# A change to a kernel

A Trainium2 kernel in raw Bass. Each change is traced through the code before it is run; then its result is given, and at the end why.

## The inputs

From the reference program:

~~~python
D_MODEL = 1024
BATCH = 1
SEQ = 256
DEPTH = 1
DEC_BATCH = 8
DEC_SEQ = 8
PAST_LEN = 1024
PAGE_SIZE = 128
GLA_HEADS = 4
GLA_DK = D_MODEL // 2 // GLA_HEADS
GLA_DV = D_MODEL // GLA_HEADS
GLA_LOWRANK = 16
GLA_GATE_NORM = 16.0
GLA_CHUNK = 16
MOBA_HEADS = 8
MOBA_HD = 64
MOBA_BLOCK = 256
MOBA_TOPK = 3
MOBA_QCHUNK = 16
ROPE_THETA = 10000.0
N_EXPERTS = 32
TOP_K = 4
D_FF = D_MODEL
SWIGLU_LIMIT = 7.0
SWIGLU_ALPHA = 1.702
MOE_BLOCK = 128
EPS = 1e-6
GLA_KW = GLA_HEADS * GLA_DK
GLA_VW = GLA_HEADS * GLA_DV
MOBA_W = MOBA_HEADS * MOBA_HD
IN_SPLITS = (GLA_KW, GLA_KW, GLA_VW, GLA_VW, GLA_LOWRANK, MOBA_W, MOBA_W, MOBA_W, D_MODEL, D_MODEL)
IN_WIDTH = 2 * GLA_KW + 2 * GLA_VW + GLA_LOWRANK + 3 * MOBA_W + 2 * D_MODEL
kernel_name = 'hybrid_gla_moba_moe_decode_step'
_drawn_inputs = setup_inputs
def setup_inputs(seed: int = 0) -> dict:
    key = jax.random.key(seed)
    ks = jax.random.split(key, 32)
    n_pages = PAST_LEN // PAGE_SIZE
    n_used = DEC_BATCH * n_pages
    n_pool = n_used + (n_used + 3) // 4
    def nrm(k, shape, scale):
        return jax.random.normal(k, shape, jnp.float32) * scale
    D = D_MODEL
    return {
        'x_prompt': nrm(ks[0], (BATCH, SEQ, D), 1.0),
        'x_sample': nrm(ks[1], (DEC_BATCH, DEC_SEQ, D), 1.0),
        'cache_k': nrm(ks[2], (DEPTH, n_pool, PAGE_SIZE, MOBA_HEADS, MOBA_HD), 1.0),
        'cache_v': nrm(ks[3], (DEPTH, n_pool, PAGE_SIZE, MOBA_HEADS, MOBA_HD), 1.0),
        'state_gla': nrm(ks[4], (DEPTH, DEC_BATCH, GLA_HEADS, GLA_DK, GLA_DV), 1.0),
        'page_table': jax.random.permutation(ks[5], n_pool)[:n_used].reshape(DEC_BATCH, n_pages).astype(jnp.int32),
        'c_prompt': nrm(ks[6], (BATCH, D), 1.0),
        'c_sample': nrm(ks[7], (DEC_BATCH, D), 1.0),
        'w_ada': nrm(ks[8], (DEPTH, D, 6 * D), D ** -0.5),
        'b_ada': nrm(ks[9], (DEPTH, 6 * D), 0.01),
        'g_norm1': 1.0 + nrm(ks[10], (DEPTH, D), 0.02),
        'w_in': nrm(ks[11], (DEPTH, D, IN_WIDTH), D ** -0.5),
        'w_gla_a2': nrm(ks[12], (DEPTH, GLA_LOWRANK, GLA_KW), GLA_LOWRANK ** -0.5),
        'b_gla_a2': nrm(ks[13], (DEPTH, GLA_KW), 0.1),
        'g_gla_head': 1.0 + nrm(ks[14], (DEPTH, GLA_DV), 0.02),
        'w_proj_gla': nrm(ks[15], (DEPTH, GLA_VW, D), GLA_VW ** -0.5),
        'w_proj_moba': nrm(ks[16], (DEPTH, MOBA_W, D), MOBA_W ** -0.5),
        'w_out': nrm(ks[17], (DEPTH, D, D), D ** -0.5),
        'g_norm2': 1.0 + nrm(ks[18], (DEPTH, D), 0.02),
        'w_router': nrm(ks[19], (DEPTH, D, N_EXPERTS), D ** -0.5),
        'b_router': nrm(ks[20], (DEPTH, N_EXPERTS), 0.01),
        'w_gate_up': nrm(ks[21], (DEPTH, N_EXPERTS, D, 2 * D_FF), D ** -0.5),
        'b_gate_up': nrm(ks[22], (DEPTH, N_EXPERTS, 2 * D_FF), 0.01),
        'w_down': nrm(ks[23], (DEPTH, N_EXPERTS, D_FF, D), D_FF ** -0.5),
        'b_down': nrm(ks[24], (DEPTH, N_EXPERTS, D), 0.01),
        'g_final': 1.0 + nrm(ks[25], (D,), 0.02),
    }
def setup_inputs(seed=0):
    import zlib
    import numpy as np
    out = dict(_drawn_inputs(seed))
    spreads = {}
    factors = {'g_norm1': 2.721,
     'g_gla_head': 3.607,
     'b_gate_up': 38.225,
     'b_down': 55.177,
     'g_final': 7.639,
     'g_norm2': 3.526,
     'b_router': 6.247}
    for name, (base, spread) in spreads.items():
        noise = np.random.default_rng([zlib.crc32(name.encode()), seed]).standard_normal(out[name].shape)
        drawn = base * np.exp(spread * noise) if base else spread * noise
        out[name] = __import__('jax').numpy.asarray(drawn.astype(out[name].dtype))
    for name, factor in factors.items():
        out[name] = (out[name] * factor).astype(out[name].dtype)
    return out
~~~

## The kernel

This version passes the check below. Parts that the changes do not touch are left out, as marked.

~~~python
from contextlib import ExitStack
import concourse.bass as bass
from concourse import mybir
F32 = mybir.dt.float32
I32 = mybir.dt.int32
U32 = mybir.dt.uint32
ACT = mybir.ActivationFunctionType
ALU = mybir.AluOpType
AX = mybir.AxisListType.X
P = 128
D = 1024
KD = D // P
NP_TOK, NB, LS = 256, 8, 8
NS_TOK = NB * LS
T = NP_TOK + NS_TOK
TILES = ((0, 128), (128, 128), (256, 64))
GH, DK, DV = 4, 128, 256
CH = 16
DELTAS = [4 * (j % 2) + 2 * (j // 2) + i for i in range(2) for j in range(4)]
DELTA_BANKS = (0, 1, 2, 7)
MH, HD = 8, 64
# ... lines 22 to 31 left out
BT = 64
# ... lines 33 to 38 left out
SLOT = 4096
RING = 6
PRE = 4
# ... lines 42 to 46 left out
for _name, _n in (("ident", 128), ("ones", 128), ("gla_p", 512), ("gla_s", 64), ("rows_s", 2),
                  ("causal", 384), ("own", 512), ("cos", 96), ("sin", 96), ("before", 128), ("iota", 64), ("stack", 32), ("erow", 1),
                  ("tri", 16), ("scan", 320), ("tokno", 12), ("half", 1)):
# ... lines 50 to 52 left out
def constants():
# ... lines 54 to 60 left out
    for j, w in enumerate(LEVELS):
# ... lines 62 to 69 left out
    half = HD // 2
    inv = (np.float32(1.0) / (np.float32(10000.0) ** (np.arange(half, dtype=np.float32) / np.float32(half)))).astype(np.float32)
    for t, (t0, n) in enumerate(TILES):
        pos = np.arange(t0, t0 + P) if t < 2 else PAGE * NPAGES + np.arange(P) % LS
        ang = (pos.astype(np.float32)[:, None] * inv[None, :]).astype(np.float32)
        c["cos"][:, half * t:half * t + half] = np.cos(ang)
        c["sin"][:, half * t:half * t + half] = np.sin(ang)
# ... lines 77 to 87 left out
    c["half"][64:] = 1
    return np.ascontiguousarray(np.concatenate([c[n] for n in CST], axis=1))
class Steps:
    def __init__(self, engine, sem):
        self.engine, self.sem, self.fixed, self.local, self.loop, self.per = engine, sem, 0, 0, None, 0
    def link(self, ins):
        ins.then_inc(self.sem, 1)
        self.local += 1
        done = self.fixed + self.local
        self.engine.wait_ge(self.sem, done if self.loop is None else self.loop * self.per + done)
# ... lines 98 to 102 left out
def decoder_layer(nc, x_prompt, x_sample, cache_k, cache_v, state_gla, page_table, c_prompt, c_sample,
# ... lines 104 to 106 left out
    with ExitStack() as ctx:
        def sb(name, shape, dt=F32):
            return ctx.enter_context(nc.sbuf_tensor(name, shape, dt))
        def sem(name):
            return ctx.enter_context(nc.semaphore(name))
        ring = sb("ring", [P, RING, SLOT])
        mem = sb("mem", [P, NMEM])
        late = ring[:, PRE:RING, :].rearrange("p a b -> p (a b)")
        def part(base, at, *dims):
            n = 1
            for d in dims:
                n *= d
            v = base[:, at:at + n]
            if len(dims) == 2:
                v = v.rearrange("p (a b) -> p a b", b=dims[1])
            if len(dims) == 3:
                v = v.rearrange("p (a b c) -> p a b c", b=dims[1], c=dims[2])
            return v
# ... lines 125 to 131 left out
        hT = part(mem, o + 2560, KD, T)
        grT = part(mem, o + 5120, KD, T)
        sq = grT
        v_tok = part(mem, o + 7680, 3, D)
        x_tok = v_tok
        aux = part(mem, o + 5120, KD, 512)
        oTm = part(mem, o + 9472, PAIRS, T)
        h2_tok = v_tok
# ... lines 140 to 146 left out
        state = part(mem, g0, GH, DV)
# ... lines 148 to 150 left out
        k128 = part(late, 5120, GH, NP_TOK)
        k_tok = part(late, 6144, 2, GH * DK)
        raw = part(mem, g0 + 3072, MH * HD)
        km = part(mem, g0 + 3072, 2, 2, DK)
        qm = part(late, 5120, 2, 8, 32)
        att_s = part(late, 5632, 2, P)
# ... lines 157 to 172 left out
        gaT = part(late, 7488, T)
# ... lines 174 to 180 left out
        colD = part(mem, small + 120, 16)
        eps = part(mem, small + 136, 1)
        eqT = part(late, 0, GH, T)
        ekT = part(late, 1280, GH, T)
        e0T = part(late, 2560, GH, T)
# ... lines 186 to 191 stand in the diff
        rstd = part(late, 6400, T)
        late_cst = CST["causal"][0]
        scT = part(mem, late_cst, KD, 32)
        mod_sb = part(mem, late_cst + 256, 512)
        ks_tok = [part(late, 7168, DK), part(late, 7296, DK), part(late, 5888, DK), part(late, 6016, DK)]
        vraw = part(late, 6976, P)
        att = part(late, 7488, 2, P)
        edec = part(late, 7744, GH, 24)
        tmp = part(late, 7840, 320)
        e32 = part(late, 8096, GH, 8)
        e64 = part(late, 8128, GH, 4)
        e128 = part(late, 8144, GH, 2)
# ... lines 204 to 251 left out
        rinv = part(mem, r0 + 2095, 3)
        topi = sb("topi", [P, 3, 8], U32)
        tok_f = sb("tok_f", [P, NCOL])
        eid = sb("eid", [P, NX + 1], I32)
        ptab = sb("ptab", [P, NB * NPAGES], I32)
# ... lines 257 to 263 stand in the diff
        vecT_ps, vecT_sb, c_exp, c_silu, cT_ps, cT_sb = (sem(n) for n in ("vecT_ps", "vecT_sb", "c_exp", "c_silu", "cT_ps", "cT_sb"))
        xT_ps, xT_sb, sq_sb, ss_ps = (sem(n) for n in ("xT_ps", "xT_sb", "sq_sb", "ss_ps"))
        ada_ps, mod_rows, modT_ps, mod_done = (sem(n) for n in ("ada_ps", "mod_rows", "modT_ps", "mod_done"))
        hp_sb, h_done, hs_done, rms_sb = sem("hp_sb"), sem("h_done"), sem("hs_done"), sem("rms_sb")
        fm_ps, fm_sb, gr_sb, tm_ps, tm_sb = (sem(n) for n in ("fm_ps", "fm_sb", "gr_sb", "tm_ps", "tm_sb"))
        gla_d, gla_a, q128_sb = sem("gla_d"), sem("gla_a"), sem("q128_sb")
        kt_ps, kt_sb, km_sb, qm_sb, att_ps, att_sb, d_ps, s_new, o_part = (
            sem(n) for n in ("kt_ps", "kt_sb", "km_sb", "qm_sb", "att_ps", "att_sb", "d_ps", "s_new", "o_part"))
        o_sq, o_norm, ot_ps, ot_sb = (sem(n) for n in ("o_sq", "o_norm", "ot_ps", "ot_sb"))
        ms_ps, ms_max, ms_exp, mt_ps, mt_sb, mo_ps, mo_sb, mot_ps, mot_sb = (
            sem(n) for n in ("ms_ps", "ms_max", "ms_exp", "mt_ps", "mt_sb", "mo_ps", "mo_sb", "mot_ps", "mot_sb"))
        q_sb, kt2_ps, kt2_sb, cs_ps, cs_max, cs_exp, cp_ps, cp_a, cp_d, co_ps, co_sb, cot_ps, cot_sb = (
            sem(n) for n in ("q_sb", "kt2_ps", "kt2_sb", "cs_ps", "cs_max", "cs_exp", "cp_ps", "cp_a", "cp_d",
                             "co_ps", "co_sb", "cot_ps", "cot_sb"))
        pj_ps, pj_sb, sq2_sb, ss2_ps, rt_ps, h2t_ps, h2t_sb = (
            sem(n) for n in ("pj_ps", "pj_sb", "sq2_sb", "ss2_ps", "rt_ps", "h2t_ps", "h2t_sb"))
        lgf_ps, lgf_sb, picked, rank_ps, hot_sb, pair_sb, slots_ps, g_max, g_exp, route_done = (
            sem(n) for n in ("lgf_ps", "lgf_sb", "picked", "rank_ps", "hot_sb", "pair_sb", "slots_ps", "g_max", "g_exp",
                             "route_done"))
        v_land = [sem("v_land0"), sem("v_land1")]
        bias_in = sem("bias_in")
        xg_ps, xg_sb, xe_ps, xe_sb, glu_sb, sig_sb, act_sb, at_ps, at_sb, y_sb = (
            sem(n) for n in ("xg_ps", "xg_sb", "xe_ps", "xe_sb", "glu_sb", "sig_sb", "act_sb", "at_ps", "at_sb", "y_sb"))
        dve_moe, zero_sb, gfin_in, gate_x_sb, gall_ps, slots_sb = (
            sem(n) for n in ("dve_moe", "zero_sb", "gfin_in", "gate_x_sb", "gall_ps", "slots_sb"))
        spread_sb, comb_ps, gated_sb, sum_sb, last_ps, last_sb = (
            sem(n) for n in ("spread_sb", "comb_ps", "gated_sb", "sum_sb", "last_ps", "last_sb"))
        x3_sb, rms3_sb, rinv_sb, out_sb = ([sem(f"{w}{t}") for t in range(3)] for w in ("x3_sb", "rms3_sb", "rinv_sb", "out_sb"))
        turns, aux_in = sem("turns"), sem("aux_in")
        k_out, v_out, gs_out, y_stored = (sem(n) for n in ("k_out", "v_out", "gs_out", "y_stored"))
        N_ADA = [[0, 1, 2, 3], [7, 9, 11, 13], [15, 17, 19, 20]]
        N_GQ, N_GK, N_TM, N_GR = 4, 5, (6, 8, 10, 12, 14), (16, 18)
        N_S0, N_BA, N_CACHE, N_PROJ = 21, 23, 27, 43
# ... lines 297 to 299 left out
        for c, c0 in enumerate((C_GV, C_GV + 512, C_MQ, C_MK, C_MV)):
            w2d[N_TM[c]] = (w_in2, c0)
        for c in range(2):
            w2d[N_GR[c]], w2d[N_BA + c], w2d[N_BA + 2 + c] = (w_in2, C_GR + 512 * c), (w_in2, C_BA + 512 * c), (w_in2, C_BB + 512 * c)
# ... lines 304 to 306 left out
        landed, total = {}, [0] * PRE
        for n in range(N_PRE):
# ... lines 309 to 311 left out
            total[n % PRE] += 16 * (NPAGES if pages else 1)
            landed[n] = total[n % PRE]
        land0 = total + [0, 0]
        used = {}
        for n, (g, q) in ada_of.items():
            used[n] = (ada_ps, 4 * g + q + 1)
        for j in range(4):
            used[N_BA + j] = (fm_ps, 33 + 4 * j)
        used[N_GQ], used[N_GK] = (fm_ps, 5), (fm_ps, 9)
        for c in range(5):
# ... lines 322 to 328 stand in the diff
            used[N_PROJ + j] = (pj_ps, jobs)
        def item(n):
            return ring[:, n % PRE, :].rearrange("p (a b) -> p a b", b=512)
        def wait_item(eng, n):
            eng.wait_ge(land[n % PRE], landed[n])
# ... lines 334 to 337 left out
        def _(sp):
# ... lines 339 to 342 left out
            for vec, at, n in ((b_ada, V_BADA, 48), (g_norm1, V_G1, 8), (g_norm2, V_G2, 8), (b_gla_a2, V_BA2, 4), (g_gla_head, V_GH, 2)):
                sp.dma_start(vraw[at:at + n, :], vec[0].rearrange("(a b) -> a b", b=P)).then_inc(vec_in, 16)
# ... lines 345 to 351 left out
            def load(n):
                if n >= PRE:
                    sp.wait_ge(*used[n - PRE])
                if n in w2d:
                    w, c0 = w2d[n]
                    sp.dma_start(item(n), w[:, c0:c0 + 512].rearrange("(k p) n -> p k n", p=P)).then_inc(land[n % PRE], 16)
                elif n in ada_of:
                    g, q = ada_of[n]
                    sp.dma_start(ring[:, n % PRE, :].rearrange("p (k n) -> p k n", k=2),
                                 w_ada[0, 2 * P * q:2 * P * (q + 1), 2048 * g:2048 * (g + 1)].rearrange("(k p) n -> p k n", p=P)).then_inc(land[n % PRE], 16)
                elif n in (N_S0, N_S0 + 1):
                    b = 4 * (n - N_S0)
                    sp.dma_start(ring[:, n % PRE, :].rearrange("p (b n) -> p b n", n=DV),
                                 state_gla[0, b:b + 4].rearrange("b h k v -> k (b h) v")).then_inc(land[n % PRE], 16)
                else:
                    sp.dma_start(ring[:, n % PRE, :].rearrange("p (k n) -> p k n", n=D),
                                 w_proj_moba[0].rearrange("(k p) n -> p k n", p=P)).then_inc(land[n % PRE], 16)
            for n in range(N_S0 - 1):
# ... lines 370 to 373 left out
            load(N_S0 - 1)
# ... lines 375 to 377 left out
            for n in range(N_S0, N_S0 + PRE):
                load(n)
            sp.wait_ge(modT_ps, 3)
            sp.dma_start(cst[:, late_cst:late_cst + 896], consts[:, late_cst:late_cst + 896]).then_inc(cst2_in, 16)
            sp.wait_ge(s_new, 2 * GH)
            sp.dma_start(gla_prompt[0, 0].rearrange("h k v -> k h v"), state).then_inc(gs_out, 16)
            for half in range(2):
# ... lines 385 to 392 stand in the diff
            sp.dma_start(aux, w_proj_gla[0][:, 0:512].rearrange("(k p) n -> p k n", p=P)).then_inc(aux_in, 16)
            sp.wait_ge(pt_in, 16)
            def key_pages(b, par):
                n = N_CACHE + 2 * par
                for j in range(NPAGES):
                    page = sp.value_load(ptab[0:1, bass.ds(b * NPAGES + j, 1)], min_val=0, max_val=cache_k.shape[1] - 1)
                    sp.dma_start(item(n)[:, j, :], k_pages[bass.ds(page, 1)].rearrange("o s n -> s (o n)")).then_inc(land[n % PRE], 16)
            for b in range(2):
                sp.wait_ge(*used[N_CACHE + 2 * b - PRE])
# ... lines 402 to 410 left out
            def expert_slot(e, s):
                if s < PRE:
                    sp.dma_start(ring[:, s, :],
                                 w_gate_up[0, bass.ds(e, 1), 2 * P * s:2 * P * (s + 1), :].rearrange("o (p k) n -> p (o k n)", p=P)).then_inc(land[s], 16)
                else:
                    k = s - PRE
                    sp.dma_start(ring[:, s, :],
                                 w_down[0, bass.ds(e, 1), 4 * P * k:4 * P * (k + 1), :].rearrange("o (p k) n -> p (o k n)", p=P)).then_inc(land[s], 16)
            for n in range(N_PRE - PRE, N_PRE):
                sp.wait_ge(*used[n])
                expert_slot(0, n % PRE)
            sp.wait_ge(cot_sb, NB + 1)
            sp.dma_start(gfin, g_final.rearrange("(o d) -> o d", o=1).to_broadcast([P, D])).then_inc(gfin_in, 16)
            sp.wait_ge(pj_sb, 24)
            for half in range(2):
                sp.dma_start(b_gu[32 * half:32 * half + 32, :], b_gate_up[0, :, 1024 * half:1024 * half + 1024]).then_inc(bias_in, 16)
            sp.wait_ge(zero_sb, 1)
            for half in range(2):
                sp.dma_start(y_out[1][64 * half:64 * half + NE, :], b_down[0, :, 512 * half:512 * half + 512]).then_inc(bias_in, 16)
            sp.wait_ge(hs_done, 2)
            sp.wait_ge(h_done, 2 * KD)
            expert_slot(0, PRE)
            expert_slot(0, PRE + 1)
# ... lines 434 to 455 left out
                out = y_prompt[0, t0:t0 + n, :] if t < 2 else y_sample.rearrange("b l d -> (b l) d")
                sp.dma_start(out, x_res[0:n, t, :]).then_inc(y_stored, 16)
            sp.wait_ge(gfin_in, 16)
            sp.wait_ge(y_stored, 48)
# ... lines 460 to 466 stand in the diff
            def tr(out, in_, n=P):
                return nc.tensor.transpose(out, in_, ident[0:n, 0:n])
            pe.wait_ge(cst_in, 32)
            pe.wait_ge(vec_in, 80)
            tr(ps[:, 0, 0:NVEC], vraw[0:NVEC, :], NVEC).then_inc(vecT_ps, 1)
            pe.wait_ge(x_in_s, 32)
            for k in range(KD):
                if k >= 3:
                    pe.wait_ge(xT_sb, k - 2)
                for t, (t0, n) in enumerate(TILES):
# ... lines 477 to 486 left out
            def ada(g, q):
# ... lines 488 to 492 left out
                w = ring[:, N_ADA[g][q] % PRE, :].rearrange("p (k n) -> p k n", k=2)
# ... lines 494 to 506 left out
            def fm_free(n):
                if n >= 3:
                    pe.wait_ge(fm_sb, n - 2)
                    if 13 <= n - 3 < 21:
                        pe.wait_ge(gr_sb, n - 15)
            def fm(n, w, M=P):
                fm_free(n)
                for k in range(KD):
                    if n == 0:
                        pe.wait_ge(h_done, k + 1)
                    last = mm(ps[0:M, n % 3, 0:T], w[:, k, :], hT[:, k, :], start=k == 0, stop=k == KD - 1)
                last.then_inc(fm_ps, 1)
            def fm_item(n0, it):
                wait_item(pe, it)
                for m in range(4):
                    fm(n0 + m, item(it)[:, :, m * P:(m + 1) * P])
# ... lines 523 to 527 left out
            pe.wait_ge(fm_sb, 1)
            for h in range(GH):
                fm_free(9 + h)
                mm(ps[:, (9 + h) % 3, 0:T], wa2[0:16, h * DK:(h + 1) * DK], gaT[0:16, :], start=True, stop=True).then_inc(fm_ps, 1)
            for c in range(5):
                wait_item(pe, N_TM[c])
                for t, (t0, n) in enumerate(TILES):
                    if 3 * c + t >= 3:
                        pe.wait_ge(tm_sb, 3 * c + t - 2)
                    for k in range(KD):
                        if t < 2:
                            last = mm(ps[0:n, 3 + t, :], hT[:, k, t0:t0 + n], item(N_TM[c])[:, k, :], start=k == 0, stop=k == KD - 1)
                            continue
                        for f in range(2):
                            last = mm(ps[64 * f:64 * f + 64, 5, 0:256], hT[:, k, t0:t0 + n], item(N_TM[c])[:, k, 256 * f:256 * f + 256],
# ... lines 543 to 555 left out
            for j in range(8):
                which, p = divmod(j, 4)
                fm_free(21 + j)
                for t, (t0, n) in enumerate(TILES):
                    last = tr(ps[:, (21 + j) % 3, t0:t0 + n], rot[0:n, which, t, p * P:(p + 1) * P], n)
                last.then_inc(fm_ps, 1)
            ada_rows(2)
            pe.wait_ge(fm_sb, 29)
# ... lines 564 to 566 left out
            for t, (t0, n) in enumerate(TILES):
# ... lines 568 to 574 left out
            def att_scores(u):
# ... lines 576 to 579 left out
                for j, (kk, qq) in enumerate(((ekT, eqT), (elT, e0T), (k32, q32), (k64, q64))):
                    last = mm(ps[:, 4, j * P:(j + 1) * P], kk[:, h, cols], qq[:, h, cols], start=True, stop=True)
                last.then_inc(att_ps, 1)
            def o_and_delta(u):
                t, h = divmod(u, GH)
                values = v_tok[:, t, h * DV:(h + 1) * DV]
# ... lines 586 to 588 left out
                if t:
                    pe.wait_ge(s_new, h + 1)
                    pe.wait_ge(q128_sb, 1)
                    mm(ps[:, 5 + u % 2, 0:DV], q128[:, h, P:2 * P], state[:, h, :], start=True, stop=False)
                mm(ps[:, 5 + u % 2, 0:DV], att[:, u % 2, :], values, start=t == 0, stop=True).then_inc(o_part, 1)
                pe.wait_ge(kt_sb, 1)
                if u >= 2:
                    pe.wait_ge(s_new, u - 1)
                mm(ps[:, u % 2, 0:DV], k_tok[:, t, h * DK:(h + 1) * DK], values, start=True, stop=True).then_inc(d_ps, 1)
# ... lines 598 to 620 left out
            def sample_out(h):
                u = 2 * GH + h
                pe.wait_ge(att_sb, u + 1)
                pe.wait_ge(qm_sb, h + 1)
                pe.wait_ge(o_norm, u - 1)
                for j in range(4):
                    mm(ps[32 * j:32 * j + 32, 5 + u % 2, 0:DV], att_s[:, u % 2, 32 * j:32 * j + 32], v_tok[:, 2, h * DV:(h + 1) * DV],
                       start=True, stop=False)
                for a in range(2):
                    for j in range(4):
                        c = 2 * j + a
# ... lines 632 to 666 stand in the diff
                    pe.wait_ge(ms_max, h - 1)
                bank = 2 + h % 2
                mm(ps[:, bank, 0:128], mqT[q0:q0 + HD, p, 0:128], mkT[q0:q0 + HD, p, 0:128], start=True, stop=True)
                mm(ps[:, bank, 128:384], mqT[q0:q0 + HD, p, 128:256], mkT[q0:q0 + HD, p, 0:256], start=True, stop=True).then_inc(ms_ps, 1)
            def prompt_probs(h):
# ... lines 672 to 677 left out
            def prompt_values(h):
                pe.wait_ge(mt_sb, h + 1)
                if h >= 2:
                    pe.wait_ge(mo_sb, h - 1)
                bank, hs = 6 + h % 2, slice(h * HD, (h + 1) * HD)
                mm(ps[:, bank, 0:HD], ptp[:, h % 2, 0:P], mv_tok[:, 0, hs], start=True, stop=True)
# ... lines 684 to 694 stand in the diff
            for p in range(PAIRS):
                for t in range(2):
                    last = tr(ps[:, 4 + p // 2, (p % 2) * 256 + t * P:(p % 2) * 256 + (t + 1) * P], om_tok[:, t, p * P:(p + 1) * P])
            last.then_inc(mot_ps, 1)
            pe.wait_ge(mot_sb, 2)
            pe.wait_ge(fm_sb, 45)
# ... lines 701 to 704 left out
            def cache_keys(b, half, par):
                nk = N_CACHE + 2 * par
                pe.wait_ge(land[nk % PRE], half * (16 * NPAGES) + landed[nk])
                for jj in range(2 * PAIRS):
# ... lines 709 to 711 left out
                    for q in range(4):
                        last = tr(ps[:, jj % 3, q * P:(q + 1) * P], item(nk)[:, 4 * f + q, p * P:(p + 1) * P])
# ... lines 714 to 730 left out
            def cache_values(b, half, par):
                nv = N_CACHE + 2 * par + 1
                pe.wait_ge(v_land[par], (half + 1) * (16 * NPAGES))
                for j in range(NPAGES + 1):
                    for p in range(PAIRS):
                        if j < NPAGES:
                            last = mm(ps[32 * p:32 * p + 32, 7, 0:P], pts[:, j, 32 * p:32 * p + 32], item(nv)[:, j, p * P:(p + 1) * P],
# ... lines 738 to 750 left out
            def turn_steps(n, k0, k1):
                if k0 == 0:
                    pe.wait_ge(aux_in, 16)
                    if n:
                        pe.wait_ge(pj_sb, n)
                for k in range(k0, k1):
                    last = mm(ps[:, 3, 0:T], aux[:, k, n * P:n * P + P], oTg[:, k, :], start=k == 0, stop=k == KD - 1)
                if k1 == KD:
                    last.then_inc(pj_ps, 1)
            def project(n):
                which, m = divmod(n, KD)
                it = N_PROJ + (0 if which == 0 else 1 if which == 1 else 2 + m // 4)
                wait_item(pe, it)
                pe.wait_ge(pj_sb, n - 3)
                if n == 16:
                    pe.wait_ge(pj_sb, 16)
                kc = PAIRS if which == 1 else KD
                w = ring[:, it % PRE, :].rearrange("p (k n) -> p k n", k=kc)
                src = (oTg, oTm, hT)[which]
                bank = ps[:, n % 4, 0:T]
                c0 = m * P if which == 1 else (m % 4) * P
                for k in range(kc):
                    last = mm(bank, w[:, k, c0:c0 + P], src[:, k, :], start=k == 0, stop=k == kc - 1)
# ... lines 774 to 779 left out
            def cache_turn(b, half, par):
                cache_scores(b)
                probs_copied(b)
                cache_keys(b + 1, half + par, 1 - par)
                pe.wait_ge(cot_sb, b)
                cache_values(b - 1, half + par - 1, 1 - par)
# ... lines 786 to 796 left out
            pe.wait_ge(pj_sb, 7)
# ... lines 798 to 812 left out
            for a in range(2):
                for j in range(4):
                    pe.wait_ge(h_done, KD + 4 * a + j + 1)
                    last = mm(ps[32 * j:32 * j + 32, 5, 0:T], w_rt[:, 4 * a + j, :], hT[:, 4 * a + j, :], start=a == 0, stop=a == 1)
            last.then_inc(lgf_ps, 1)
            pe.wait_ge(lgf_sb, 1)
            for t, (t0, n) in enumerate(TILES):
                last = mm(ps[0:n, 6, NE * t:NE * t + NE], lg_f[:, t0:t0 + n], const("stack"), start=True, stop=True)
            last.then_inc(rt_ps, 1)
            for t, (t0, n) in enumerate(TILES):
                for f in range(2):
                    if 2 * t + f >= 4:
                        pe.wait_ge(h2t_sb, 2 * t + f - 3)
                    for q in range(4):
                        last = tr(ps[0:n, (2 * t + f) % 4, q * P:(q + 1) * P], hT[:, 4 * f + q, t0:t0 + n])
# ... lines 828 to 837 left out
            def gather(par, n):
                pe.wait_ge(hot_sb, n + 1)
                for t, (_, rows) in enumerate(TILES):
                    for f in range(2):
                        last = mm(ps[64 * f:64 * f + 64, 0, :], hot[par][0:rows, t, :], h2_tok[0:rows, t, 512 * f:512 * f + 512],
# ... lines 843 to 850 left out
            def gate_up_bias(par):
                for q in range(4):
                    rows = slice(32 * (q // 2), 32 * (q // 2) + 32)
                    mm(ps[64 * (q % 2):64 * (q % 2) + 64, 2 + q // 2, :], sel_e[rows, par:par + 1].to_broadcast([32, BT]),
                       b_gu[rows, 512 * (q % 2):512 * (q % 2) + 512], start=True, stop=False)
            def gate_up(n, weights):
                pe.wait_ge(xe_sb, n + 1)
                for s in range(PRE):
                    pe.wait_ge(land[s], weights + land0[s])
                    w = ring[:, s, :].rearrange("p (k n) -> p k n", k=2)
# ... lines 861 to 870 left out
            def down(n, weights, copied):
                pe.wait_ge(xg_sb, copied)
                pe.wait_ge(at_sb, n + 1)
                for s in range(2):
                    pe.wait_ge(land[PRE + s], weights)
                    w = ring[:, PRE + s, :].rearrange("p (k n) -> p k n", k=4)
# ... lines 877 to 881 left out
            def combine(par, t, bank, done):
                t0, n = TILES[t]
                for f in range(2):
                    rows = slice(64 * f, 64 * f + 64)
                    last = mm(ps[0:n, bank + f, :], spread[par][rows, t0:t0 + n], y_out[par][rows, :], start=True, stop=True)
# ... lines 887 to 915 left out
            for t, (t0, n) in enumerate(TILES):
# ... lines 917 to 919 left out
            for i in range(10):
                if i > 1:
                    pe.wait_ge(h2t_sb, i + 5)
                for q in range(4):
                    m, bank, cols = 4 * (i % 2) + q, 4 + i % 2, slice(q * P, (q + 1) * P)
                    if i < 2:
                        last = mm(ps[:, bank, cols], modT[:, 5, m, 0:1].to_broadcast([P, P]), ident, start=True, stop=True)
                    elif i < 4:
                        last = mm(ps[0:NS_TOK, bank, cols], gate_x[:, m, :], ident, start=True, stop=True)
                    else:
                        t0, n = TILES[(i - 4) // 2]
                        last = tr(ps[0:n, bank, cols], xT[:, m, t0:t0 + n])
# ... lines 932 to 988 left out
        def _(act):
# ... lines 990 to 999 left out
            def shifted(shift, before):
                for k in range(KD):
                    act.wait_ge(hp_sb, before + k + 1)
                    a.activation(hT[:, k, 0:NP_TOK], hT[:, k, 0:NP_TOK], ACT.Identity, bias=modT[:, shift, k, 0:1]).then_inc(h_done, 1)
            shifted(0, 0)
            for n in range(13):
                act.wait_ge(fm_ps, n + 1)
                bank = ps[:, n % 3, 0:T]
                if n == 0:
                    a.copy(gaT[0:16, :], bank[0:16, :]).then_inc(fm_sb, 1)
                elif n < 5:
                    a.copy(gqT[:, n - 1, :], bank).then_inc(fm_sb, 1)
                elif n < 9:
                    a.copy(gkT[:, n - 5, :], bank).then_inc(fm_sb, 1)
                else:
                    h = n - 9
                    a.activation(elT[:, h, :], bank, ACT.Identity, bias=vT[:, V_BA2 + h:V_BA2 + h + 1]).then_inc(fm_sb, 1)
# ... lines 1017 to 1027 left out
            for n in range(13, 21):
                act.wait_ge(fm_ps, n + 1)
                a.activation(grT[:, n - 13, :], ps[:, n % 3, 0:T], ACT.Sigmoid).then_inc(fm_sb, 1)
            for n in range(21, 29):
                act.wait_ge(fm_ps, n + 1)
                which, p = divmod(n - 21, 4)
                a.copy((mqT, mkT)[which][:, p, :], ps[:, n % 3, 0:T]).then_inc(fm_sb, 1)
            act.wait_ge(kt_ps, 1)
            a.copy(k_tok[:, 0, :], ps[:, 2, :])
            a.copy(k_tok[:, 1, :], ps[:, 7, :])
# ... lines 1038 to 1043 stand in the diff
                    u = GH * t + h
                    act.wait_ge(o_part, u + 1)
                    if u >= 2:
                        act.wait_ge(o_norm, u - 1)
# ... lines 1048 to 1059 stand in the diff
                    act.wait_ge(mo_sb, h - 1)
                e = pexp[:, h % 2, :]
                x = pin[:, h % 2, :]
                for t, (c0, c1) in enumerate(((0, P), (P, 3 * P))):
# ... lines 1064 to 1070 stand in the diff
                a.copy(ptp[:, h % 2, :], ps[:, 4 + h % 2, 0:384]).then_inc(mt_sb, 1)
            act.wait_ge(mot_ps, 1)
            for f in range(2):
                a.copy(oTm[:, 2 * f:2 * f + 2, 0:NP_TOK], ps[:, 4 + f, :].rearrange("p (a b) -> p a b", b=NP_TOK)).then_inc(mot_sb, 1)
            def cache_keys(b):
# ... lines 1076 to 1105 left out
            for t, (t0, n) in enumerate(TILES):
# ... lines 1107 to 1114 left out
            def sigmoid(n):
                act.wait_ge(glu_sb, n + 1)
                a.activation(sig, glu, ACT.Sigmoid, scale=ALPHA).then_inc(sig_sb, 1)
# ... lines 1118 to 1124 left out
            for i in range(10):
                act.wait_ge(h2t_ps, 7 + i)
                half = slice(512 * (i % 2), 512 * (i % 2) + 512)
                if i < 4:
                    n = P if i < 2 else NS_TOK
                    to = (gate_p if i < 2 else gate_s)[0:n, half]
                else:
                    n = TILES[(i - 4) // 2][1]
                    to = x_res[0:n, (i - 4) // 2, half]
# ... lines 1134 to 1154 left out
            for t in range(3):
                n = TILES[t][1]
                act.wait_ge(x3_sb[t], 1)
                a.activation(ring[0:n, 3 + t, 0:D], x_res[0:n, t, :], ACT.Square, accum_out=ssq[0:n, t:t + 1]).then_inc(rms3_sb[t], 1)
# ... lines 1159 to 1161 left out
        def _(dve):
# ... lines 1163 to 1194 left out
            def modulated(shift):
                hs = hT[:, :, NP_TOK:T].rearrange("p k (b l) -> p k b l", l=LS)
                link(v.tensor_tensor(hT[:, :, NP_TOK:T], xT[:, :, NP_TOK:T], rstd[:, None, NP_TOK:T].to_broadcast([P, KD, NS_TOK]), ALU.mult))
                link(v.tensor_tensor(hs, hs, s1[:, :, 1:9, None].to_broadcast([P, KD, NB, LS]), ALU.mult))
                v.tensor_tensor(hs, hs, modT[:, shift, :, 1:9, None].to_broadcast([P, KD, NB, LS]), ALU.add).then_inc(hs_done, 1)
                for k in range(KD):
                    v.scalar_tensor_tensor(hT[:, k, 0:NP_TOK], xT[:, k, 0:NP_TOK], s1[:, k, 0:1], rstd[:, 0:NP_TOK], ALU.mult, ALU.mult).then_inc(hp_sb, 1)
# ... lines 1202 to 1209 left out
            def against(out, at):
                for w, ln in ((0, CH), (1, LS)):
                    b = chunks(bT, w)
                    ref = b[:, :, :, at(ln):at(ln) + 1]
# ... lines 1214 to 1225 left out
            def decay(step):
                if step == 0:
                    dve.wait_ge(fm_sb, 13)
# ... lines 1229 to 1266 left out
            for n in range(15):
                c, t = divmod(n, 3)
                rows = TILES[t][1]
                dve.wait_ge(tm_ps, n + 1)
                bank = ps[0:rows, 3 + t, :]
                if t == 2:
                    to = v_tok[0:rows, 2, 512 * c:512 * c + 512] if c < 2 else raw[0:rows, :] if c < 4 else mv_tok[0:rows, 2, :]
                    for f in range(2):
                        last = v.tensor_copy(to[:, 256 * f:256 * f + 256], ps[64 * f:64 * f + 64, 5, 0:256])
                        if c < 2:
                            last = v.tensor_copy(v_tok[NS_TOK:P, 2, 512 * c + 256 * f:512 * c + 256 * f + 256], ps[64 * f:64 * f + 64, 5, 0:256])
                    if c in (2, 3):
                        link(last)
                        bank = raw[0:rows, :]
                    else:
                        last.then_inc(tm_sb, 1)
                elif c < 2:
                    v.tensor_copy(v_tok[0:rows, t, 512 * c:512 * c + 512], bank).then_inc(tm_sb, 1)
                elif c == 4:
                    v.tensor_copy(mv_tok[0:rows, t, :], bank).then_inc(tm_sb, 1)
                if 2 <= c < 4:
                    x = bank.rearrange("p (h a d) -> p h a d", a=2, d=HD // 2)
                    r = rot[0:rows, c - 2, t, :].rearrange("p (h a d) -> p h a d", a=2, d=HD // 2)
                    cos = const("cos")[0:rows, None, 32 * t:32 * t + 32].to_broadcast([rows, MH, 32])
                    sin = const("sin")[0:rows, None, 32 * t:32 * t + 32].to_broadcast([rows, MH, 32])
                    s = tmp[0:rows, 0:256].rearrange("p (h d) -> p h d", d=32)
# ... lines 1293 to 1303 left out
            for m in range(8):
                dve.wait_ge(fm_sb, 14 + m)
                v.tensor_tensor(grT[:, m, :], ps[:, (13 + m) % 3, 0:T], grT[:, m, :], ALU.mult).then_inc(gr_sb, 1)
            modulation(2)
            dve.wait_ge(fm_sb, 29)
# ... lines 1309 to 1317 left out
            def new_state(u):
                t, h = divmod(u, GH)
                dve.wait_ge(d_ps, u + 1)
                if t == 0:
                    v.tensor_copy(state[:, h, :], ps[:, u % 2, 0:DV]).then_inc(s_new, 1)
                else:
                    dve.wait_ge(o_part, u + 1)
                    v.scalar_tensor_tensor(state[:, h, :], state[:, h, :], e128[:, h, t:t + 1], ps[:, u % 2, 0:DV], ALU.mult, ALU.add).then_inc(s_new, 1)
            def normed(u):
                t, h = divmod(u, GH)
                n = P
                dve.wait_ge(o_sq, u + 1)
                if u >= 2:
                    dve.wait_ge(o_norm, u - 1)
                link(v.reciprocal(colB[0:n, u % 2:u % 2 + 1], colC[0:n, u % 2:u % 2 + 1]))
                if t and h == 0:
                    dve.wait_ge(ot_ps, t)
                v.tensor_scalar(o_tok[0:n, h * DV:(h + 1) * DV], ps[0:n, 5 + u % 2, 0:DV], colB[0:n, u % 2:u % 2 + 1], None, ALU.mult).then_inc(o_norm, 1)
# ... lines 1336 to 1349 left out
            for u in range(2 * GH):
# ... lines 1351 to 1353 left out
                if u:
                    normed(u - 1)
                if u == GH:
                    gated(0)
            normed(2 * GH - 1)
            def sample_masks(h):
                if h >= 2:
                    dve.wait_ge(o_part, 2 * GH + h - 1)
                    dve.wait_ge(d_ps, 2 * GH + 8 * (h - 1))
                else:
                    dve.wait_ge(att_ps, 2 * GH)
                    dve.wait_ge(kt_sb, 1)
                q = e0T[:, h, NP_TOK:T].rearrange("p (j a l) -> p j a l", a=2, l=LS)
                for a in range(2):
                    to = qm[:, h % 2].rearrange("p (j a) n -> p j a n", a=2)[:, :, a, LS * a:LS * a + LS]
                    last = v.tensor_copy(to, q[:, :, a, :])
                last.then_inc(qm_sb, 1)
                v.tensor_tensor(km[:, h % 2], ks_tok[h][:, None, :].to_broadcast([P, 2, DK]),
                                const("rows_s")[:, :, None].to_broadcast([P, 2, DK]), ALU.mult).then_inc(km_sb, 1)
            def sample_masked(h):
                n, u = NS_TOK, 2 * GH + h
                if h >= 2:
                    dve.wait_ge(o_part, u - 1)
                dve.wait_ge(att_ps, u + 1)
                to = att_s[0:n, u % 2, :].rearrange("p (q i) -> p q i", i=32)[:, :, 0:16]
                src, keep = (z.rearrange("p (q i) -> p q i", i=16) for z in (ps[0:n, 4, 0:n], const("gla_s")[0:n, 0:n]))
                v.tensor_tensor(to, src, keep, ALU.mult).then_inc(att_sb, 1)
            sample_masks(0)
            sample_masked(0)
# ... lines 1383 to 1400 stand in the diff
                dve.wait_ge(mo_ps, h + 1)
                link(v.reciprocal(colD[:, 2 * (h % 2):2 * (h % 2) + 2], colC[:, 2 * (h % 2):2 * (h % 2) + 2]))
                for t in range(2):
                    last = v.tensor_scalar(om_tok[:, t, h * HD:(h + 1) * HD], ps[:, 6 + h % 2, t * HD:(t + 1) * HD],
                                           colD[:, 2 * (h % 2) + t:2 * (h % 2) + t + 1], None, ALU.mult)
# ... lines 1406 to 1423 left out
            def queries(b):
                for hh in range(2):
                    rows = slice(64 * hh, 64 * hh + 64)
                    last = v.tensor_copy(qs[rows, :, 8 * hh:8 * hh + 8], mqT[rows, :, bass.ds(b * LS + NP_TOK, LS)])
# ... lines 1428 to 1460 left out
            def cache_out(b):
                dve.wait_ge(cot_ps, b + 1)
                for hh in range(2):
                    rows = slice(64 * hh, 64 * hh + 64)
                    src = ps[rows, 7, 0:P].rearrange("p (a r) -> p a r", r=32)[:, :, 8 * hh:8 * hh + 8]
                    last = v.tensor_copy(oTm[rows, :, bass.ds(b * LS + NP_TOK, LS)], src)
                last.then_inc(cot_sb, 1)
            def projected(n):
                which, m = divmod(n, KD)
# ... lines 1470 to 1479 stand in the diff
                    link(v.tensor_tensor(w, bank[:, NP_TOK:T].rearrange("p (b l) -> p b l", l=LS),
                                         modT[:, 2, m, 1:9, None].to_broadcast([P, NB, LS]), ALU.mult))
                    v.tensor_tensor(xT[:, m, NP_TOK:T], xT[:, m, NP_TOK:T], tmp[:, 0:NS_TOK], ALU.add).then_inc(pj_sb, 1)
                    dve.wait_ge(pj_sb, n + 1)
                    v.tensor_tensor(sq[:, m, :], xT[:, m, :], xT[:, m, :], ALU.mult).then_inc(sq2_sb, 1)
# ... lines 1485 to 1512 left out
            for t, (t0, n) in enumerate(TILES):
# ... lines 1514 to 1531 left out
            for t, (t0, n) in enumerate(TILES):
                v.scalar_tensor_tensor(slot1[0:n, t, 0:NE], ps[0:n, 4, NE * t:NE * t + NE], 1.0, pick[0:n, t, :], ALU.add, ALU.mult)
            link(v.tensor_copy(sel[:, 0:NE], const("stack")))
            def token_slots(par, n):
                for t, (_, rows) in enumerate(TILES):
                    v.tensor_scalar(hot[par][0:rows, t, :], const("iota")[0:rows, :], 1.0, slot1[0:rows, t, bass.ds(n, 1)], ALU.add, ALU.is_equal)
# ... lines 1538 to 1543 left out
            for t, (t0, n) in enumerate(TILES):
# ... lines 1545 to 1570 left out
            for t, (t0, n) in enumerate(TILES):
                last = v.reciprocal(gsum[0:n, t:t + 1], gsum[0:n, t:t + 1])
            link(last)
            for t, (t0, n) in enumerate(TILES):
# ... lines 1575 to 1583 left out
            for t, (_, n) in enumerate(TILES):
# ... lines 1585 to 1597 left out
            def activated(n):
                dve.wait_ge(slot_used, n * RING + PRE)
# ... lines 1600 to 1611 left out
            def summed(t, bank):
                n = TILES[t][1]
                g = (gate_s if t == 2 else gate_p)[0:n, :]
                return (v.tensor_tensor(y_gated[0:n, :].rearrange("p (f d) -> p f d", f=2), ps[0:n, bank:bank + 2, :],
                                        g.rearrange("p (f d) -> p f d", f=2), ALU.mult),
                        lambda: v.tensor_tensor(x_res[0:n, t, :], x_res[0:n, t, :], y_gated[0:n, :], ALU.add))
            def add_rows(t, bank, tiles):
                dve.wait_ge(comb_ps, tiles + 1)
                dve.wait_ge(sum_sb, tiles)
                first, second = summed(t, bank)
# ... lines 1622 to 1627 left out
            for half in range(2):
                rows = slice(BT * half, BT * half + BT)
                v.tensor_scalar(tok_f[rows, :], ps[0:BT, 7, 0:NCOL], float(FREE), None, ALU.add)
                v.tensor_copy(gate_sl[rows, :], ps[0:BT, 7, NCOL:2 * NCOL])
# ... lines 1632 to 1689 left out
        def _(pool):
            g = nc.gpsimd
            pool.wait_ge(pt_in, 16)
            def value_pages(b, par):
                n = N_CACHE + 2 * par + 1
                for j in range(NPAGES):
                    page = pool.value_load(ptab[0:1, bass.ds(b * NPAGES + j, 1)], min_val=0, max_val=cache_k.shape[1] - 1)
                    pool.dma_start(item(n)[:, j, :], v_pages[bass.ds(page, 1)].rearrange("o s n -> s (o n)")).then_inc(v_land[par], 16)
            for b in range(2):
                pool.wait_ge(*used[N_CACHE + 2 * b + 1 - PRE])
# ... lines 1700 to 1706 left out
            pool.wait_ge(pj_sb, 24)
# ... lines 1708 to 1713 left out
def kernel(**inputs):
# ... lines 1715 to 1721 left out
    args += [nc.dram_tensor(f"out_{i}", shape, F32, kind="ExternalOutput").ap() for i, shape in enumerate(_OUTS)]
# ... lines 1723 to 1725 left out
~~~

## The check

Each version is built for the chip and then run in the instruction-level simulator with its race detector on. The run must end, and the outputs must be finite and agree with the reference within bounds. A version can fail by a data race, a semaphore race, a deadlock, NaN or inf, wrong values, a read of memory that it has not written, or a refusal by the build. The simulator fills memory that was never written with NaN and refuses most reads of bytes that still belong to an earlier tile. The race detector takes semaphore waits and drains, with what follows from them, as order. Queue order serves between TensorE's matmuls and transposes, except in the row-tile case below; on another engine it does not order a compute instruction's write after an earlier compute instruction's read, whatever the distance. It also counts as data races, when nothing orders them, two engines on one PSUM bank and 32-partition quadrant, reads included; two matmuls from different row tiles of one tiling mode into one bank and quadrant; and two Pool instructions in which different Q7 cores both read or both write the same 16 partitions, the cores being counted from each operand's start partition. A wait on an engine's compute instruction covers its earlier compute instructions. Most reads of SBUF or PSUM bytes last written under another tensor's name are refused, padding included.

## Change 1, to the kernel above

~~~diff
--- before.py
+++ after.py
@@ -186,6 +186,8 @@
         elT = part(late, 3840, GH, T)
         baT = part(late, 0, KD, T)
         bbT = part(late, 2560, KD, T)
+        ba_m = [part(late, at, T) for at in (6144, 6464, 6784, 7424)] + [baT[:, m, :] for m in range(4, KD)]
+        bb_m = [bbT[:, m, :] for m in range(KD)]
         craw = part(late, 0, D)
         cexp = part(late, 1024, D)
         bT = part(late, 5120, GH, T)
@@ -257,7 +259,7 @@
         ps = ctx.enter_context(nc.psum_tensor("ps", [P, 8, 512], F32))
         land = [sem(f"land{i}") for i in range(RING)]
         slot_used = sem("slot_used")
-        s0_used = sem("s0_used")
+        s0_used = [sem("s0_used0"), sem("s0_used1")]
         cst2_in = sem("cst2_in")
         cst_in, vec_in, c_in, x_in_s, wsm_in, pt_in = (sem(n) for n in ("cst_in", "vec_in", "c_in", "x_land", "wsm_in", "pt_in"))
         dve_step, act_step, eps_sb = sem("dve_step"), sem("act_step"), sem("eps_sb")
@@ -322,7 +324,7 @@
             used[N_TM[c]] = (tm_ps, 3 * c + 3)
         used[N_GR[0]], used[N_GR[1]] = (fm_ps, 17), (fm_ps, 21)
         for half in range(2):
-            used[N_S0 + half] = (s0_used, 16 * (half + 1))
+            used[N_S0 + half] = (s0_used[half], 16)
         for b in range(NB):
             used[N_CACHE + 2 * b], used[N_CACHE + 2 * b + 1] = (kt2_ps, 8 * b + 8), (co_ps, b + 1)
         for j, jobs in enumerate((8, 16, 20, 24)):
@@ -385,8 +387,7 @@
                 sp.wait_ge(s_new, 2 * GH + 8 * GH)
                 n = N_S0 + half
                 sp.dma_start(gla_sample[0, 4 * half:4 * half + 4].rearrange("b h k v -> k (b h) v"),
-                             ring[:, n % PRE, :].rearrange("p (b n) -> p b n", n=DV)).then_inc(s0_used, 16)
-                sp.wait_ge(s0_used, 16 * (half + 1))
+                             ring[:, n % PRE, :].rearrange("p (b n) -> p b n", n=DV)).then_inc(s0_used[half], 16)
             for n in range(N_S0 + PRE, N_CACHE):
                 load(n)
             sp.wait_ge(ot_sb, 3)
@@ -460,7 +461,8 @@
             sp.wait_ge(k_out, 32)
             sp.wait_ge(v_out, 32)
             sp.wait_ge(gs_out, 16)
-            sp.wait_ge(s0_used, 32)
+            sp.wait_ge(s0_used[0], 16)
+            sp.wait_ge(s0_used[1], 16)
         @block.tensor
         def _(pe):
             mm = nc.tensor.matmul
@@ -632,35 +634,47 @@
                         prior = ring[:, (N_S0 + c // 4) % PRE, ((c % 4) * GH + h) * DV:((c % 4) * GH + h + 1) * DV]
                         last = mm(ps[32 * j:32 * j + 32, 5 + u % 2, 0:DV], qm[:, h % 2, c, :], prior, start=False, stop=a == 1)
                 last.then_inc(o_part, 1)
-            def sample_deltas(h):
+            def sample_deltas(h, a):
                 pe.wait_ge(km_sb, h + 1)
-                for i, c in enumerate(DELTAS):
+                for i in range(4 * a, 4 * a + 4):
                     rows = slice(32 * (i % 4), 32 * (i % 4) + 32)
                     pe.wait_ge(s_new, max(2 * GH, 2 * GH + 8 * h + i - 3))
                     if h == 0 and i == 2:
                         pe.wait_ge(ot_sb, 2)
-                    mm(ps[:, DELTA_BANKS[i % 4], 0:DV], km[rows, h % 2, i // 4, :], v_tok[rows, 2, h * DV:(h + 1) * DV],
+                    mm(ps[:, DELTA_BANKS[i % 4], 0:DV], km[rows, h % 2, a, :], v_tok[rows, 2, h * DV:(h + 1) * DV],
                        start=True, stop=True).then_inc(d_ps, 1)
+            def gate_steps(n, bank, k0, k1):
+                it, m = N_BA + (n - 29) // 4, (n - 29) % 4
+                if k0 == 0:
+                    wait_item(pe, it)
+                    pe.wait_ge(fm_sb, n if bank == 3 else n - 1)
+                for k in range(k0, k1):
+                    last = mm(ps[:, bank, 0:T], item(it)[:, k, m * P:(m + 1) * P], hT[:, k, :], start=k == 0, stop=k == KD - 1)
+                if k1 == KD:
+                    last.then_inc(fm_ps, 1)
             sample_scores(0)
             o_transposes(1)
             wait_item(pe, N_S0)
             wait_item(pe, N_S0 + 1)
+            sample_out(0)
             for h in range(GH):
-                sample_out(h)
                 if h + 1 < GH:
                     sample_scores(h + 1)
-                sample_deltas(h)
+                sample_deltas(h, 0)
+                gate_steps(29 + h, 3, 0, 4)
+                sample_deltas(h, 1)
+                gate_steps(29 + h, 3, 4, 8)
+                if h + 1 < GH:
+                    sample_out(h + 1)
+            pe.wait_ge(s_new, 10 * GH)
             o_transposes(2)
-            pe.wait_ge(s_new, 10 * GH)
             pe.wait_ge(ot_sb, 3)
-            def gate_job(n):
-                it, m = N_BA + (n - 29) // 4, (n - 29) % 4
-                wait_item(pe, it)
-                if n >= 31:
-                    pe.wait_ge(fm_sb, n - 1)
-                for k in range(KD):
-                    last = mm(ps[:, n % 2, 0:T], item(it)[:, k, m * P:(m + 1) * P], hT[:, k, :], start=k == 0, stop=k == KD - 1)
-                last.then_inc(fm_ps, 1)
+            def gate_run(a, z):
+                while a < z:
+                    n, k0 = 33 + a // KD, a % KD
+                    k1 = min(KD, k0 + z - a)
+                    gate_steps(n, n % 2, k0, k1)
+                    a += k1 - k0
             def prompt_scores(h):
                 p, q0 = h // 2, HD * (h % 2)
                 if h >= 2:
@@ -684,11 +698,11 @@
                 mm(ps[:, bank, HD:2 * HD], ptp[:, h % 2, P:2 * P], mv_tok[:, 0, hs], start=True, stop=False)
                 mm(ps[:, bank, HD:2 * HD], ptp[:, h % 2, 2 * P:3 * P], mv_tok[:, 1, hs], start=False, stop=True).then_inc(mo_ps, 1)
             for h in range(MH):
-                gate_job(29 + 2 * h)
+                gate_run(12 * h, 12 * h + 4)
                 if h:
                     prompt_values(h - 1)
                 prompt_scores(h)
-                gate_job(30 + 2 * h)
+                gate_run(12 * h + 4, 12 * h + 12)
                 prompt_probs(h)
             prompt_values(MH - 1)
             pe.wait_ge(mo_sb, MH)
@@ -1038,6 +1052,10 @@
             for h in range(0, GH, 2):
                 last = a.copy(late[:, 7168 - 640 * h:7168 - 640 * h + 2 * DK], ps[:, 3, h * DK:(h + 2) * DK])
             last.then_inc(kt_sb, 1)
+            def gate(n):
+                act.wait_ge(fm_ps, n + 1)
+                m = n - 29
+                a.activation((ba_m + bb_m)[m], ps[:, 3 if m < 4 else n % 2, 0:T], ACT.Sigmoid).then_inc(fm_sb, 1)
             n = P
             for t in range(3):
                 for h in range(GH):
@@ -1048,12 +1066,11 @@
                     a.activation(tmp[0:n, 0:DV], ps[0:n, 5 + u % 2, 0:DV], ACT.Square, accum_out=colA[0:n, u % 2:u % 2 + 1]).then_inc(act_step, 1)
                     act.wait_ge(act_step, 4 + u)
                     a.activation(colC[0:n, u % 2:u % 2 + 1], colA[0:n, u % 2:u % 2 + 1], ACT.Sqrt, scale=1.0 / DV, bias=eps[0:n]).then_inc(o_sq, 1)
-            def gate(n):
-                act.wait_ge(fm_ps, n + 1)
-                m = n - 29
-                a.activation((baT if m < 8 else bbT)[:, m % 8, :], ps[:, n % 2, 0:T], ACT.Sigmoid).then_inc(fm_sb, 1)
+                    if t == 2:
+                        gate(29 + h)
             for h in range(MH):
-                gate(29 + 2 * h)
+                if h % 2:
+                    gate(33 + (3 * h - 1) // 2)
                 act.wait_ge(ms_max, h + 1)
                 if h >= 2:
                     act.wait_ge(mt_ps, h - 1)
@@ -1064,7 +1081,7 @@
                     last = a.activation(e[:, c0:c1], x[:, c0:c1], ACT.Exp, scale=HD ** -0.5, bias=colB[:, 2 * (h % 2) + t:2 * (h % 2) + t + 1],
                                         accum_out=colC[:, 2 * (h % 2) + t:2 * (h % 2) + t + 1])
                 last.then_inc(ms_exp, 1)
-                gate(30 + 2 * h)
+                gate(33 + (3 * h + 1) // 2)
                 act.wait_ge(mt_ps, h + 1)
                 if h >= 2:
                     act.wait_ge(mo_ps, h - 1)
@@ -1383,18 +1400,17 @@
             gated(1)
             for h in range(GH):
                 u = 2 * GH + h
+                if h + 1 < GH:
+                    sample_masked(h + 1)
                 for i, c in enumerate(DELTAS):
-                    if h and i == 2:
-                        normed(u - 1)
-                    if h + 1 < GH and i == 3:
-                        sample_masks(h + 1)
-                    if h + 1 < GH and i == 5:
-                        sample_masked(h + 1)
+                    if i == 4:
+                        if h + 1 < GH:
+                            sample_masks(h + 1)
+                        normed(u)
                     dve.wait_ge(d_ps, 2 * GH + 8 * h + i + 1)
                     dve.wait_ge(o_part, u + 1)
                     s0 = ring[:, (N_S0 + c // 4) % PRE, ((c % 4) * GH + h) * DV:((c % 4) * GH + h + 1) * DV]
                     v.scalar_tensor_tensor(s0, s0, edec[:, h, 16 + c:17 + c], ps[:, DELTA_BANKS[i % 4], 0:DV], ALU.mult, ALU.add).then_inc(s_new, 1)
-            normed(3 * GH - 1)
             gated(2)
             dve.wait_ge(gs_out, 16)
             def prompt_out(h):
@@ -1470,10 +1486,10 @@
                 dve.wait_ge(pj_ps, n + 1)
                 bank = ps[:, 3, 0:T] if n < 4 else ps[:, n % 4, 0:T]
                 if which == 0:
-                    v.tensor_tensor(baT[:, m, :], bank, baT[:, m, :], ALU.mult).then_inc(pj_sb, 1)
+                    v.tensor_tensor(ba_m[m], bank, ba_m[m], ALU.mult).then_inc(pj_sb, 1)
                 elif which == 1:
                     link(v.tensor_tensor(bbT[:, m, :], bank, bbT[:, m, :], ALU.mult))
-                    v.tensor_tensor(hT[:, m, :], baT[:, m, :], bbT[:, m, :], ALU.add).then_inc(pj_sb, 1)
+                    v.tensor_tensor(hT[:, m, :], ba_m[m], bbT[:, m, :], ALU.add).then_inc(pj_sb, 1)
                 else:
                     v.scalar_tensor_tensor(xT[:, m, 0:NP_TOK], bank[:, 0:NP_TOK], modT[:, 2, m, 0:1], xT[:, m, 0:NP_TOK], ALU.mult, ALU.add)
                     w = tmp[:, 0:NS_TOK].rearrange("p (b l) -> p b l", l=LS)
~~~

### Trace

1. Hunks in order.
   - `ba_m`/`bb_m` name gate buffers: `ba_m[0..3]` at late 6144, 6464, 6784, 7424, the rest in the old `baT`/`bbT` places.
   - `s0_used` becomes two semaphores, with `used[N_S0+half]`, the store loop and the final waits following it.
   - PE: `sample_deltas(h, a)` is split in halves, and `gate_steps` puts jobs 29..32 into bank 3 between them. `sample_out(h+1)` moves to the loop end, `o_transposes(2)` goes behind `s_new` 40, and `gate_run` does jobs 33..44 in banks 0/1.
   - ACT: `gate` moves up, with four calls in the t == 2 units and twelve in the MoBA loop.
   - DVE: `sample_masked`, `sample_masks` and `normed` are re-placed, and `projected` uses `ba_m`.

2. Do the four new regions hit live data? `T` is 320, so they span 6144..6464, 6464..6784, 6784..7104 and 7424..7744. `k_tok` is 6144..7168 and `att` is 7488..7744. Both are read by PE in `o_and_delta(u)` for u below 8. ACT writes only after `act.wait_ge(fm_ps, n + 1)`, with n at least 29, and PE increments that after those matmuls. PE matmuls complete in program order, so the reads are over. `ks_tok` is 7168..7424 and 5888..6144, `qm` 5120..5632, `att_s` 5632..5888, `edec` from 7744, `tmp` from 7840: all disjoint. `rstd` (6400..6720) and `bT` (5120..6400) overlap, but their DVE uses precede the `s_new` values PE waited for.

3. Must the regions survive until `projected(0..15)`? The second norm's `rstd` comes after those jobs. The addresses of `pin`, `pexp`, `ptp`, `rot` and the cache buffers stand in left-out lines, so no overlap can be shown there.

4. Are values written under `ba_m` read before being written? `projected` reads `ba_m[m]` after `pj_ps`. The `pe.wait_ge(fm_sb, 45)` printed ahead of the turn code requires all 16 gates (29 + 16 = 45). `(ba_m + bb_m)[m]` with m 0..15 indexes two lists of eight. This closes.

5. Store semaphores. SP waits `s_new` 40, stores slot 1 on `s0_used[0]` and slot 2 on `s0_used[1]`. `load(25)` waits `used[21] = (s0_used[0], 16)`, and `load(26)` waits the other. Two DMAs in flight on one semaphore would mix completions. Here each has its own, so full 16 means its own data. The printed names total roughly 140 semaphores, below the 256 on the core, of which some are reserved.

6. Bank 3 for job 29. Its last printed reader is the ACT copy ending in `kt_sb`, which PE awaited in `o_and_delta`. Do `o_transposes` use bank 3? Its body is left out. If `o_transposes(1)` did, `pe.wait_ge(ot_sb, 2)` at h = 0, i = 2 precedes job 29. For `o_transposes(2)` only 64 tokens times eight blocks are needed, 512 columns. A use of bank 3 there would race with `gate(32)`, since `s_new` 40 does not cover it. The printed lines do not decide this; the wait at i == 2, the first use of bank 2, suggests bank 2 for it.

7. Delta banks. Delta i goes to bank `DELTA_BANKS[i % 4]` and waits `s_new` 8 + 8h + i − 3. For h = 1, i = 4 that is 17, which is delta 0 of h = 1 consumed. The last, h = 3, i = 7, waits 36, which is delta 3. Row tile and bank both follow i % 4, so each bank keeps one row tile. `i // 4` equals `a`. Gate matmuls with K = 128 sit alone in bank 3, so their `start` clears no other group.

8. Deadlock in the sample loop, h = 0. PE: `sample_out(0)` needs `att_sb` 9 and `qm_sb` 1, both from `sample_masks(0)`/`sample_masked(0)`. Then `sample_scores(1)`, deltas 0..3, gate k 0..3. DVE: `sample_masked(1)` takes `att_ps` 10, then deltas 0..3, and at i = 4 `sample_masks(1)`, then `normed(8)`, which needs `o_sq` 9. ACT gives `o_sq` 9 after `o_part` 9 and before `gate(29)`, so no cycle. `normed(8)` also needs `ot_ps` 2, and `o_transposes(1)` was issued before. PE deltas 4..7 need `s_new` 9..12, given by DVE's first four. `gate(29)` gets `fm_ps` 30.
   - h = 1: `sample_masks(2)` waits `o_part` 9 and `d_ps` 16, the deltas of h = 0, protecting `km[0]` and `qm[0]`.
   - Last: `sample_out(3)` at the end of h = 2 waits `o_norm` 10, which means unit 9; `normed(9)` ran in h = 1. The same wait frees bank 6. `sample_masked(3)` waits `o_part` 10 before rewriting `att_s` slot 1, which unit 9 read.
   - Job 30 waits `fm_sb` 30, meaning `gate(29)` has read bank 3.

9. The bank of `o_transposes(2)` against deltas. `normed(11)` now precedes deltas 4..7 of h = 3, so `o_norm` no longer implies that they were consumed. The moved `pe.wait_ge(s_new, 10 * GH)` is 40 = 8 + 32, and stands before the transposes. That covers banks 0, 1, 2 and 7.

10. `gate_run` counts. Eight heads times 12 steps is 96, twelve jobs of eight. h = 0: k 0..3 of job 33 (bank 1, waits `fm_sb` 32), scores(0) to bank 2, rest of 33, then k 0..3 of 34 (bank 0, waits `fm_sb` 33). Scores(1) writes bank 3 only after this wait, so `gate(32)` has finished reading it. h = 1: the first four steps finish 34, the next eight do 35, waiting `fm_sb` 34. h = 7 ends 43, then 44.
    ACT order: 33; 34, 35; 36; 37, 38; and at h = 7, 33 + 20 // 2 = 43 and 33 + 22 // 2 = 44. No skip or repeat.

11. Can that order hang? Job 35 needs `gate(33)`, which ACT runs in head 0 after `ms_exp`, needing only `ms_max` 1 and PE's finished job 33. Job 37 starts within h = 2 and needs `fm_sb` 36, `gate(35)`, run in ACT head 1 before its `mt_ps` 2 wait. Job 38 in h = 3 needs `gate(36)`, ACT head 2 before `mt_ps` 3. Each is behind work PE has already issued, so nothing cycles.

12. Ring items. Jobs 29..32 use item 23, 33..36 item 24, 37..40 item 25, 41..44 item 26. `used[23]` is `fm_ps` 33, met exactly after job 32. Items 23 and 24 are issued in `range(N_S0, N_S0 + PRE)` before the sample phase; 25 and 26 follow the stores, which need only `s_new` 40.

13. Weighing. No printed line yields a fault. The riskiest new access is ACT's read of bank 3 beside later PE writes there; for `prompt_scores(1)` it is closed by job 34's `fm_sb` 33 wait. What remains open is the unseen bank of `o_transposes(2)` and unseen late buffers over the new addresses. The forecast is a pass, with a data race as the likeliest alternative.

Verdict before the run: it passes the check (chance of passing: 80 in 100).

### Result

The version passed the check. It also gave the right result on a Trainium2 chip.

## Why change 1 passed

A near version failed with a data race:

~~~text
PsumBankConflict: PSUM bank conflict (core 0): DVE READ(ps) and the earlier PE WRITE(ps) both use PSUM bank 2, partitions 0-31, and nothing orders them: the earlier instruction is PE instruction #679 and engine DVE is only synchronized with PE instructions through #668.
Prior Instruction I-1828 :  PE Matmult out=[dt.float32@ps_set+1088:[[4096, 128], [1, 64]]] in=[dt.float32@mem_set:[[28248, 128], [32, 4], [1, 16]], dt.float32@mem_set+21568:[[28248, 128], [1, 128]]] start_tensor_calc=True stop_tensor_calc=True tile_size=(128, 128) tile_position=(0, 0) 
[cut]
~~~

From that version to this one:

~~~diff
--- before.py
+++ after.py
@@ -667,6 +667,6 @@
                 if h + 1 < GH:
                     sample_out(h + 1)
+            pe.wait_ge(s_new, 10 * GH)
             o_transposes(2)
-            pe.wait_ge(s_new, 10 * GH)
             pe.wait_ge(ot_sb, 3)
             def gate_run(a, z):
~~~

The easiest place to break is PSUM bank 2 at the end of the sample loop. Delta 6 of the last head goes to `DELTA_BANKS[2]`, bank 2, and DVE reads it in `scalar_tensor_tensor`. PE waits only for `s_new` 8 + 24 + 7 − 3 = 36 before its last delta, so the reads of deltas 4 to 7 may still be pending when `o_transposes(2)` is reached.

The old kernel ran `normed(3*GH-1)` after all eight deltas, so the norm that the transposes need likely covered those reads (the wait itself is in a left-out line). Change 1 runs `normed(u)` at `i == 4`, before them. `pe.wait_ge(s_new, 10 * GH)`, value 40 = 8 + 32, now stands before the transposes and restores the order.

The near version has that wait one line later. Its message names a PE write at `ps_set+1088`, which is 2·512 + 64, so bank 2, and a DVE read ordered only after PE through #668. The DVE instruction is not printed; likely it is the read of delta 6. The deciding rule, that two engines on one bank and quadrant must be ordered, comes from the check and the PSUM skill page. Bank 3 for jobs 29 to 32 is kept apart by the `kt_sb` and `fm_sb` waits.

The trace in hindsight. The forecast was right. Step 9 decided it: it saw that `normed(11)` now precedes deltas 4..7 and that the moved wait of 40 covers banks 0, 1, 2 and 7. Step 13 ranked bank 3 as the riskiest access, while the near run shows it was bank 2. Steps 3 and 6 rested on left-out lines. Step 6 guessed bank 2 for `o_transposes(2)`; the message, with a likely match to that call, supports it. The pass leaves no reported conflict on the unseen late buffers or on bank 3.

To carry over. When a normalisation or similar step is moved ahead of other reads on its engine, check which later PSUM writes relied on its semaphore to cover those reads, and that another wait now stands before them.
